# A change to a kernel

A Trainium2 kernel in raw Bass. Each change is traced through the code before it is run; then its result is given, and at the end why.

## The inputs

From the reference program:

~~~python
D_MODEL = 1024
BATCH = 1
SEQ = 1024
DEPTH = 1
CHUNK = 64
Q_BLOCK = 128
MEM_LEN = 256
NORM_EPS = 1e-6
MIX_WIDTH = D_MODEL
MLA_WIDTH = MIX_WIDTH // 2
RWKV_WIDTH = MIX_WIDTH - MLA_WIDTH
MLA_HEADS = 8
MLA_V_DIM = MLA_WIDTH // MLA_HEADS
MLA_NOPE_DIM = MLA_V_DIM
MLA_ROPE_DIM = MLA_NOPE_DIM // 2
MLA_Q_RANK = 3 * D_MODEL // 16
MLA_KV_RANK = D_MODEL // 8
ROPE_THETA = 10000.0
RWKV_HEAD = 64
RWKV_HEADS = RWKV_WIDTH // RWKV_HEAD
DECAY_RANK = 32
ICL_RANK = 32
GATE_RANK = 96
VRES_RANK = 32
GN_EPS = 64e-5
CA_HEADS = 4
CA_HEAD_DIM = D_MODEL // CA_HEADS
D_FF = 4 * D_MODEL
MLA_COLS = MLA_Q_RANK + MLA_KV_RANK + MLA_ROPE_DIM
RWKV_COLS0 = 3 * RWKV_WIDTH + DECAY_RANK + ICL_RANK + GATE_RANK
RWKV_COLS = RWKV_COLS0 + VRES_RANK
IN_COLS0 = MLA_COLS + RWKV_COLS0
IN_COLS = MLA_COLS + RWKV_COLS
kernel_name = "hybrid_mla_rwkv7_stream_encoder"
~~~

The reference program's inputs, by name, type and shape:

~~~text
x: float32 [1, 1024, 1024]
mem: float32 [1, 256, 1024]
positions: int32 [1, 1024]
mix_norm: float32 [1, 1024]
w_in_first: float32 [1024, 2048]
w_in_rest: float32 [0, 1024, 2080]
shift_mu_first: float32 [1696]
shift_mu_rest: float32 [0, 1728]
mla_q_norm: float32 [1, 192]
mla_w_uq: float32 [1, 192, 768]
mla_kv_norm: float32 [1, 128]
mla_w_ukv: float32 [1, 128, 1024]
mla_out_norm: float32 [1, 512]
rwkv_w0: float32 [1, 512]
rwkv_w2: float32 [1, 32, 512]
rwkv_a0: float32 [1, 512]
rwkv_a2: float32 [1, 32, 512]
rwkv_g2: float32 [1, 96, 512]
rwkv_v0: float32 [0, 512]
rwkv_v2: float32 [0, 32, 512]
rwkv_k_k: float32 [1, 512]
rwkv_k_a: float32 [1, 512]
rwkv_r_k: float32 [1, 8, 64]
rwkv_ln_w: float32 [1, 512]
rwkv_ln_b: float32 [1, 512]
w_out: float32 [1, 1024, 1024]
ca_norm: float32 [1, 1024]
mem_norm: float32 [1024]
ca_wq: float32 [1, 1024, 1024]
ca_wkv: float32 [1, 1024, 2048]
ca_wo: float32 [1, 1024, 1024]
mlp_norm: float32 [1, 1024]
mlp_w_up: float32 [1, 1024, 4096]
mlp_w_down: float32 [1, 4096, 1024]
final_norm: float32 [1024]
~~~

## The kernel

This version passes the check below. Parts that the changes do not touch are left out, as marked.

~~~python
from contextlib import ExitStack
import math
import numpy as np
import concourse.bass as bass
from concourse import mybir
F32 = mybir.dt.float32
F32R = mybir.dt.float32r
I32 = mybir.dt.int32
ACT = mybir.ActivationFunctionType
ALU = mybir.AluOpType
AX_X = mybir.AxisListType.X
P = 128
D = 1024
S = 1024
KT = D // P
NW = S // P
HALF = 512
MEM = 256
# ... lines 19 to 21 left out
BLK = 16
# ... lines 23 to 25 left out
MLA_HEADS = 8
PAIRS = 4
CA_HEADS = 4
QR, KVR, ROPE = 192, 128, 32
# ... lines 30 to 36 left out
V_MIX, V_CA, V_MLP, V_FIN, V_MEM, V_MU = 0, 8, 16, 24, 32, 40
# ... lines 38 to 42 left out
C_HO, C_ONE, C_INV, C_SGN, C_NH, C_PI2, C_EM, C_EP = 1920, 1922, 1923, 1924, 1925, 1941, 1942, 1943
# ... lines 44 to 50 stand in the diff
    part, free = i[:, None], i[None, :]
    same = part // CH == free // CH
    c[:, C_ID:C_ID + P] = np.eye(P)
# ... lines 54 to 63 left out
    half = ROPE // 2
# ... lines 65 to 84 left out
        self.sem, self.names, self.n = semaphore, names, len(names)
# ... lines 86 to 88 left out
    def at(self, name, turn=0):
        return (turn + 1) * self.n + self.pos[name]
# ... lines 91 to 94 left out
def build(nc, x_t, mem_t, pos, wall, vecs, con_d, headw, wv_d, lora_d, out_t):
# ... lines 96 to 117 stand in the diff
        vech = sb("vech", [P, 12])
# ... lines 119 to 124 stand in the diff
        def two(b):
            return PS[:, b:b + 2, :].rearrange("p a n -> p (a n)")
# ... lines 127 to 132 stand in the diff
        mK = hs_[:, 2048:3072]
# ... lines 134 to 179 left out
        rST = tmp[:, :, :].rearrange("p a (c h n) -> p (a c) h n", h=2, n=HD)
# ... lines 181 to 202 stand in the diff
        a_stored, a_blocks_loaded, x_blocks_stored = sem("a_stored"), sem("a_blocks_loaded"), sem("x_blocks_stored")
        xx_loaded = [sem(f"xx_loaded{g}") for g in range(NW // 2)]
# ... lines 205 to 213 stand in the diff
        sq_ready = sem("sq_ready")
# ... lines 215 to 230 stand in the diff
                                            "var1", "var", "rstd", "one", "csc", "css", "kr1", "kr2", "kr",
# ... lines 232 to 234 left out
        M_PE = Steps(sem("mla_pe"), ["q", "k", "s0", "s1", "t0"]
# ... lines 236 to 244 left out
        MO_DVE = Steps(sem("mla_out_dve"), ["var", "rstd", "norm", "out"])
# ... lines 246 to 290 left out
        pe_names += ["mean0", "mean1", "vs", "vb0", "vb1", "lg0", "lg1"]
        act_names += ["ysq"]
        dve_names += ["yc0", "yc1", "var", "yn0", "yn1", "yl", "yb", "out0", "out"]
# ... lines 294 to 300 stand in the diff
                                             ([f"s{g + 1}"] if g < 7 else []) + [f"t{g}"]
                                             + ([f"o{g // 2 - 1}"] if g in (2, 4, 6) else [])] + ["o3"])
        C_ACT = Steps(sem("ca_act"), [x for g in range(8) for x in
# ... lines 304 to 333 stand in the diff
            for k in (1, 2):
                sp.dma_start(matrices[k], zeros).then_inc(zeros_stored, 16)
            with sp.Fori(0, PAIRS) as p:
                sp.wait_ge(R_PE.sem, R_PE.at("lg1", p - 1))
                sp.dma_start(lora, lora_d[bass.ds(p, 1)].rearrange("a p n -> (a p) n")).then_inc(lora_loaded, 16)
                sp.wait_ge(M_PE.sem, M_PE.at("k", 2 * p - 1))
                sp.dma_start(headw_sb, headw[bass.ds(p, 1)].rearrange("a p n -> (a p) n")).then_inc(headw_loaded, 16)
                for n in range(4):
                    sp.wait_ge(R_DVE.sem, R_DVE.at(f"al{n}", p))
# ... lines 343 to 346 left out
                sp.dma_start(blocks_in_dram(1), bX).then_inc(x_blocks_stored, 16)
                sp.dma_start(blocks_in_dram(2), bXT).then_inc(x_blocks_stored, 16)
                sp.wait_ge(M_PE.sem, M_PE.at("o7", 2 * p))
                nc.sync.sem_inc(sp_turn, 1)
                sp.wait_ge(x_blocks_stored, 32 * (p + 1))
                for w in range(NW):
                    for k in range(2):
                        sp.dma_start(rXX[w][:, k], window_in_dram(1 + k, w)).then_inc(xx_loaded[w // 2], 16)
            sp.wait_ge(R_DVE.sem, R_DVE.at("out", PAIRS - 1))
# ... lines 356 to 388 stand in the diff
# ... lines 389 to 398 left out
                pool.wait_ge(R_DVE.sem, R_DVE.at("kt", p))
# ... lines 400 to 402 left out
                for w in range(NW):
# ... lines 404 to 408 left out
                    nc.gpsimd.tensor_tensor(
                        rDg[s][0:HD],
                        ident[0:HD, 0:HD].rearrange("p (a b n) -> p a b n", a=1, b=1).broadcast_to([HD, 2, 2, HD]),
                        rWT[:, 2 * w:2 * w + 2].rearrange("p c (h n) -> p c h n", n=1).broadcast_to([HD, 2, 2, HD]),
                        ALU.mult).then_inc(R_POOL.sem, R_POOL.one(f"dg_{w}"))
# ... lines 414 to 425 stand in the diff
                        pool.wait_ge(acc_free, U_O + 2)
                    pool.wait_ge(C_PE.sem, C_PE.at(f"o{2 * a + 1}", i - 1))
                    nc.gpsimd.sem_inc(pool_turn, 1)
                    for k in range(2):
                        nc.gpsimd.tensor_copy(cQh[a][:, k, :], cQ[:, bass.ds(4 * i + (2 * a + k), 1), :].rearrange(
                            "p a t -> p (a t)")).then_inc(ca_stage, 1)
# ... lines 432 to 459 stand in the diff
                    last = nc.tensor.matmul(PS[:, 4, w:w + 1], ssum[:, win(w)], con[:, C_ONE:C_ONE + 1],
# ... lines 461 to 463 left out
                for w in range(NW):
                    last = nc.tensor.matmul(PS[:, 5 + w // 4, P * (w % 4):P * (w % 4) + P],
# ... lines 466 to 476 stand in the diff
                nc.tensor.matmul(PS[:, half, :], con[96:P, C_E1:C_E1 + P], proj[96:P, T_GK, hs], start=True, stop=True)
                last = nc.tensor.matmul(PS[:, 2 + half, :], con[96:P, C_E2:C_E2 + P], proj[96:P, T_GK, hs],
# ... lines 479 to 507 left out
            with pe.Fori(0, PAIRS) as p:
                def halves(k):
                    return slice(HALF * k, HALF * k + HALF)
                def head(hd, between):
# ... lines 512 to 542 left out
                    def turn(q):
# ... lines 544 to 801 left out
                last.then_inc(MO_PE.sem, MO_PE.one("turn"))
            pe.wait_ge(mm_dve, 8)
# ... lines 804 to 806 left out
            pe.wait_ge(mm_dve, 10)
            for w in range(2):
# ... lines 809 to 843 stand in the diff
# ... lines 844 to 846 left out
                    if g >= 2:
                        pe.wait_ge(C_ACT.sem, C_ACT.at(f"e{g - 2}", i))
                    else:
                        pe.wait_ge(C_ACT.sem, C_ACT.at(f"e{g + 6}", i - 1))
# ... lines 851 to 857 left out
                def cturn(g):
                    pe.wait_ge(C_DVE.sem, C_DVE.at(f"p{g}", i))
                    if g >= 2:
                        pe.wait_ge(C_DVE.sem, C_DVE.at(f"c{g - 2}", i))
                    else:
                        pe.wait_ge(C_DVE.sem, C_DVE.at(f"c{g + 6}", i - 1))
                    for k in range(2):
                        for w in range(2):
                            last = nc.tensor.transpose(PS[:, 6 + g % 2, win(2 * k + w)], cP[g % 2][:, w, win(k)], ident)
                    last.then_inc(C_PE.sem, C_PE.one(f"t{g}"))
# ... lines 868 to 876 stand in the diff
                                                    cPT[o % 2][:, k, :], start=(k == 0), stop=(k == 1))
                    last.then_inc(C_PE.sem, C_PE.one(f"o{o}"))
                cscores(0)
                for g in range(8):
# ... lines 881 to 883 left out
                    if g in (2, 4, 6):
# ... lines 885 to 900 stand in the diff
        def _(act):
            for st in (M_ACT, MO_ACT, R_ACT, C_ACT):
                nc.scalar.sem_inc(st.sem, st.n)
            def square(i, src):
                nc.scalar.activation(tmp[:, i % 2, :], src, ACT.Square).then_inc(sq_ready, 1)
# ... lines 906 to 924 stand in the diff
# ... lines 925 to 927 left out
            nc.scalar.activation(mCos, mT[1], ACT.Sin, bias=con[:, C_PI2:C_PI2 + 1], scale=-1.0).then_inc(
# ... lines 929 to 937 left out
            with act.Fori(0, PAIRS) as p:
# ... lines 939 to 970 left out
                def during_first(q):
                    if q == "qk":
                        for k in range(2):
                            act.wait_ge(R_PE.sem, R_PE.at(f"lw{k}", p))
                            nc.scalar.sem_inc(act_turn, 1)
                            nc.scalar.activation(rT1[:, halves(k)], PS[:, 7, :], ACT.Tanh, bias=par(0),
                                                 scale=0.5).then_inc(R_ACT.sem, R_ACT.one(f"tw{k}"))
                    if q == 0:
                        for k in range(2):
                            act.wait_ge(R_PE.sem, R_PE.at(f"la{k}", p))
                            nc.scalar.sem_inc(act_turn, 1)
                            nc.scalar.activation(rK[:, halves(k)], PS[:, 7, :], ACT.Tanh, bias=par(4),
                                                 scale=0.5).then_inc(R_ACT.sem, R_ACT.one(f"ta{k}"))
# ... lines 984 to 1041 left out
                        nc.scalar.activation(rT1, rY, ACT.Square).then_inc(R_ACT.sem, R_ACT.one("ysq"))
# ... lines 1043 to 1103 stand in the diff
                    if g >= 2:
# ... lines 1105 to 1107 left out
                    for w in range(2):
                        c = 2 * g + w
                        e = nc.scalar.activation(cP[g % 2][:, w, :], PS[:, 4 + g % 2, MEM * w:MEM * w + MEM], ACT.Exp,
                                                 bias=cBias[:, c:c + 1], scale=CA_SCALE, accum_out=cSum[:, c:c + 1])
                    e.then_inc(C_ACT.sem, C_ACT.one(f"e{g}"))
# ... lines 1113 to 1134 stand in the diff
            nc.vector.sem_inc(acc_free, 2)
            nc.vector.sem_inc(hid_ready, 2)
            for st in (M_DVE, MO_DVE, R_DVE, C_DVE):
                nc.vector.sem_inc(st.sem, st.n)
            def norm(n):
                dve.wait_ge(nsum_ready, n + 1)
                nc.vector.tensor_scalar(small[:, 0:8], PS[:, 4, 0:NW], 1.0 / D, EPS, ALU.mult, ALU.add).then_inc(
# ... lines 1142 to 1162 stand in the diff
                    nc.vector.tensor_copy(ssum[:, :], tmp[:, 0, :]).then_inc(sq_added, 1)
                else:
                    dve.wait_ge(sq_added, kt)
                    nc.vector.tensor_tensor(ssum[:, :], ssum[:, :], tmp[:, kt % 2, :], ALU.add).then_inc(sq_added, 1)
            dve.wait_ge(vec_loaded, 16)
            nc.vector.tensor_scalar(omu[:, :], vec[:, V_MU:V_MU + 16], -1.0, 1.0, ALU.mult, ALU.add).then_inc(vec_made, 1)
# ... lines 1169 to 1182 stand in the diff
                                                   ALU.mult, ALU.add).then_inc(acc_free, 1)
# ... lines 1184 to 1238 left out
            with dve.Fori(0, PAIRS) as p:
# ... lines 1240 to 1345 left out
                        r(nc.vector.tensor_tensor(rK, rT1, rWi, ALU.mult), "kt")
# ... lines 1347 to 1360 left out
                def substitute(columns):
                    for j in columns:
                        shape = [P, BLK - 1 - j, j + 1]
# ... lines 1364 to 1447 left out
                def mo(ins, name):
                    ins.then_inc(MO_DVE.sem, MO_DVE.one(name))
                    dve.wait_ge(MO_DVE.sem, MO_DVE.at(name, p))
# ... lines 1451 to 1455 left out
                mo(nc.vector.tensor_tensor(o_all, o_all, mSt.rearrange("p (a n) -> p a n", n=1).broadcast_to(
# ... lines 1457 to 1481 stand in the diff
            dve.wait_ge(mm_pe, 1)
            nc.vector.tensor_scalar(small[:, 32:34], PS[:, 4, 0:2], 1.0 / D, EPS, ALU.mult, ALU.add).then_inc(mm_dve, 1)
            dve.wait_ge(mm_act, 2)
# ... lines 1485 to 1515 stand in the diff
                def own(name):
                    dve.wait_ge(C_DVE.sem, C_DVE.at(name, i))
# ... lines 1518 to 1524 left out
                def normalise(g):
                    cols = slice(2 * g, 2 * g + 2)
                    dve.wait_ge(C_ACT.sem, C_ACT.at(f"e{g}", i))
# ... lines 1528 to 1531 left out
                def copy_cpt(g):
                    dve.wait_ge(C_PE.sem, C_PE.at(f"t{g}", i))
# ... lines 1534 to 1545 stand in the diff
                    if g < 7:
# ... lines 1547 to 1584 stand in the diff
                nc.vector.scalar_tensor_tensor(proj[:, kt, :], H[:, kt, :], vec[:, V_FIN + kt:V_FIN + kt + 1], two(5),
# ... lines 1586 to 1600 left out
    at = mla + 3 * rw
# ... lines 1602 to 1641 left out
def kernel(**inputs):
# ... lines 1643 to 1646 left out
    for name, a in layout(**inputs).items():
        a = np.ascontiguousarray(a)
        arrays[f"in_{name}_dram"] = a
        args.append(nc.dram_tensor(f"in_{name}_dram", a.shape, mybir.dt.from_np(a.dtype), kind="ExternalInput").ap())
    args.append(nc.dram_tensor("out_0_dram", (KT, P, S), F32, kind="ExternalOutput").ap())
# ... lines 1652 to 1654 left out
~~~

## The check

Each version is built for the chip and then run in the instruction-level simulator with its race detector on. The run must end, and the outputs must be finite and agree with the reference within bounds. A version can fail by a data race, a semaphore race, a deadlock, NaN or inf, wrong values, a read of memory that it has not written, or a refusal by the build. The simulator fills memory that was never written with NaN and refuses most reads of bytes that still belong to an earlier tile.

## Change 1, to the kernel above

~~~diff
--- before.py
+++ after.py
@@ -44,7 +44,7 @@
 NCON = 1944
 U_IN, U_OUT, U_MK, U_MV, U_Q, U_O, U_MLP = 0, 16, 24, 32, 40, 48, 56
 UNITS = U_MLP + 64
-MEM_UNITS = U_Q - U_MK
+RING = 4
 def constants():
     c = np.zeros((P, NCON), np.float32)
     i = np.arange(P)
@@ -96,22 +96,13 @@
     with ExitStack() as ctx:
         def sb(name, shape, dt=F32):
             return ctx.enter_context(nc.sbuf_tensor(name, shape, dt))
-        def overlay(*specs):
-            made, size = [], 0
-            for name, shape, dt in specs:
-                with nc.sbuf_tensor(name, shape, dt) as t:
-                    made.append(t)
-                size = max(size, int(np.prod(shape[1:])))
-            sb(specs[0][0] + "_place", [P, size])
-            return made
         def sem(name):
             return ctx.enter_context(nc.semaphore(name))
-        xn, sa = overlay(("xn", [P, KT, 2, S], F32R), ("sa", [P, 16384], F32))
-        proj, hid, sbx, memr = overlay(("proj", [P, 16, S], F32), ("hid", [P, KT, 2, S], F32R),
-                                       ("sbx", [P, 16384], F32), ("memr", [P, 16384], F32R))
+        sa = sb("sa", [P, 16384])
+        proj = sb("proj", [P, 16, S])
         H = sb("H", [P, KT, S])
-        wraw, sc_w = overlay(("wraw", [P, 2, KT * P], F32), ("sc_w", [P, 2048], F32))
-        wsp, sc_s = overlay(("wsp", [P, 2, KT, 2, P], F32R), ("sc_s", [P, 4096], F32))
+        sc_w = sb("sc_w", [P, 2048])
+        sc_s = sb("sc_s", [P, 4096])
         con = sb("con", [P, NCON])
         vec = sb("vec", [P, NV])
         omu = sb("omu", [P, 16])
@@ -119,6 +110,7 @@
         small = sb("small", [P, 128])
         tmp = sb("tmp", [P, 2, S])
         ssum = sb("ssum", [P, S])
+        small_mem = sb("mem_sum", [P, MEM])[:, :]
         mOsq = sb("o_squares", [P, HD])[:, :]
         ident = con[:, C_ID:C_ID + P]
         PS = ctx.enter_context(nc.psum_tensor("PS", [P, 8, HALF], F32))
@@ -127,6 +119,10 @@
         def win(w):
             return slice(P * w, P * w + P)
         hs_ = H[:, :, :].rearrange("p k t -> p (k t)")
+        sbx = proj[:, :, :].rearrange("p k t -> p (k t)")
+        xn = sa[:, 0:8192].rearrange("p (k t) -> p k t", k=KT)
+        hid = proj[:, 0:KT, :]
+        ring = sc_s[:, :].rearrange("p (b k n) -> p b k n", b=RING, k=KT)
         mV = sa[:, 12288:16384].rearrange("p (w n) -> p w n", w=NW)
         mO = hs_[:, 0:1024].rearrange("p (w n) -> p w n", w=NW)
         mQ = hs_[:, 1024:2048]
@@ -181,22 +177,21 @@
         rWT = small[0:HD, 32:64].rearrange("p (c h) -> p c h", h=2)
         def mixed(t):
             return proj[:, T_K + t if t < 4 else T_R + t - 4, :]
-        cQ = sbx[:, 0:8192].rearrange("p (k t) -> p k t", k=KT)
         cMem = sbx[:, 0:2048].rearrange("p (k t) -> p k t", k=KT)
         cMt = sbx[:, 2048:4096].rearrange("p (k t) -> p k t", k=KT)
-        cMs = sbx[:, 16128:16384]
-        cK = sbx[:, 8192:10240].rearrange("p (k t) -> p k t", k=KT)
-        cV = sbx[:, 10240:12288].rearrange("p (k t) -> p k t", k=2)
-        memn = memr[:, 12288:16384].rearrange("p (k a t) -> p k a t", k=KT, a=2)
-        cVT = [sbx[:, 4096 + MEM * n:4096 + MEM * n + MEM] for n in range(2)]
-        cVh = [sbx[:, 12288 + 512 * n:12800 + 512 * n].rearrange("p (k n) -> p k n", k=2) for n in range(2)]
-        cP = [sbx[:, 13312 + 512 * n:13824 + 512 * n].rearrange("p (w n) -> p w n", w=2) for n in range(2)]
-        cPT = [sbx[:, 14336 + 1024 * n:15360 + 1024 * n].rearrange("p (k q) -> p k q", k=2) for n in range(2)]
-        cQh = [tmp[:, :, :], sa[:, 14336:16384].rearrange("p (k t) -> p k t", k=2)]
+        cV = sbx[:, 2048:4096].rearrange("p (k t) -> p k t", k=2)
+        memn = sbx[:, 12288:14336].rearrange("p (k t) -> p k t", k=KT)
+        cK = sbx[:, 14336:16384].rearrange("p (k t) -> p k t", k=KT)
+        cQ = sa[:, 8192:16384].rearrange("p (k t) -> p k t", k=KT)
+        cMs = small_mem
+        cVh = [sbx[:, 4096 + 512 * n:4608 + 512 * n].rearrange("p (k n) -> p k n", k=2) for n in range(2)]
+        cP = [sbx[:, 5120 + 512 * n:5632 + 512 * n].rearrange("p (w n) -> p w n", w=2) for n in range(2)]
+        cPT = [sbx[:, 6144 + 1024 * n:7168 + 1024 * n].rearrange("p (k q) -> p k q", k=2) for n in range(2)]
+        cQh = [sbx[:, 8192 + 2048 * n:10240 + 2048 * n].rearrange("p (k t) -> p k t", k=2) for n in range(2)]
         cMax, cBias, cSum, cInv = (small[:, 16 * n:16 * n + 16] for n in range(4))
         con_loaded, vec_loaded = sem("con_loaded"), sem("vec_loaded")
         x_loaded = [sem(f"x_loaded{k}") for k in range(KT)]
-        raw_loaded = [sem("raw_loaded0"), sem("raw_loaded1")]
+        w_loaded = [sem(f"w_loaded{b}") for b in range(RING)]
         pos_loaded, wv_loaded, headw_loaded = sem("pos_loaded"), sem("wv_loaded"), sem("headw_loaded")
         lora_loaded, mem_loaded = sem("lora_loaded"), sem("mem_loaded")
         zeros_made, zeros_stored = sem("zeros_made"), sem("zeros_stored")
@@ -205,9 +200,6 @@
         sp_turn = sem("sp_turn")
         stored = sem("stored")
         vec_made = sem("vec_made")
-        w_split = sem("w_split")
-        w_head = sem("w_head")
-        mem_head, mem_split = sem("mem_head"), sem("mem_split")
         acc_ready = sem("acc_ready")
         acc_free = sem("acc_free")
         proj_part = sem("proj_part")
@@ -215,16 +207,11 @@
         sq_added = sem("sq_added")
         nsum_ready, var_ready, std_ready, rstd_ready, nb_ready = (
             sem("nsum_ready"), sem("var_ready"), sem("std_ready"), sem("rstd_ready"), sem("nb_ready"))
-        scaled = sem("scaled")
-        head_ready = sem("head_ready")
         xn_ready = sem("xn_ready")
-        h_added = sem("h_added")
         ssum_zero = sem("ssum_zero")
         pool_turn = sem("pool_turn")
         act_turn = sem("act_turn")
-        relu_ready, hsq_ready, hhead_ready, hid_ready = (
-            sem("relu_ready"), sem("hsq_ready"), sem("hhead_ready"), sem("hid_ready"))
-        ca_hi, ca_lo = sem("ca_hi"), sem("ca_lo")
+        hid_ready = sem("hid_ready")
         out_scaled = sem("out_scaled")
         MP_ACT = Steps(sem("mla_pre_act"), ["sq1", "sq2", "sq3", "sin", "cos", "std"] + [f"v{w}" for w in range(NW)])
         MP_DVE = Steps(sem("mla_pre_dve"), ["posf", "ang", "turns", "m1", "r1", "m2", "r2", "clamp", "abs",
@@ -294,7 +281,6 @@
         pool_names += ["gpow"]
         R_PE, R_ACT, R_DVE, R_POOL = (Steps(sem("rwkv_pe"), pe_names), Steps(sem("rwkv_act"), act_names),
                                       Steps(sem("rwkv_dve"), dve_names), Steps(sem("rwkv_pool"), pool_names))
-        vt_copied, vt_turned = sem("vt_copied"), sem("vt_turned")
         mm_act, mm_dve, mm_pe = sem("mem_act"), sem("mem_dve"), sem("mem_pe")
         ca_stage = sem("ca_stage")
         C_PE = Steps(sem("ca_pe"), ["s0"] + [x for g in range(8) for x in
@@ -304,30 +290,28 @@
                                       [f"e{g}"] + ([f"h{g // 2 - 1}"] if g in (3, 5, 7) else [])] + ["h3"])
         C_DVE = Steps(sem("ca_dve"), ["m0", "b0"] + [x for g in range(8) for x in
                                                      [f"r{g}", f"p{g}"] + ([f"m{g + 1}", f"b{g + 1}"] if g < 7 else [])
-                                                     + ([f"c{g - 1}"] if g else [])
-                                                     + ([f"l{g // 2 - 2}"] if g in (4, 6) else [])]
-                      + ["c7", "l2", "l3"])
+                                                     + ([f"c{g - 1}"] if g else [])]
+                      + ["c7"])
         STEPS = (MP_ACT, MP_DVE, MP_PE, MO_PE, MO_ACT, MO_DVE, M_PE, M_ACT, M_DVE, R_PE, R_ACT, R_DVE, R_POOL, C_PE, C_ACT, C_DVE)
-        def by_pool(u):
-            return u - MEM_UNITS if u >= U_Q else u
+        def done(u):
+            return u + RING + 1
+        def freed(u):
+            return u + 3
         block = ctx.enter_context(nc.Block())
         @block.sync
         def _(sp):
             def weights(u0, n):
-                with sp.Fori(0, n // 2) as i:
-                    for k in range(2):
-                        if U_MK + 2 <= u0 <= U_Q + 1:
-                            sp.wait_ge(mem_split, 2 * i + (u0 - U_MK - 1 + k))
-                        else:
-                            sp.wait_ge(w_split, 2 * i + (by_pool(u0) + k + 1))
-                        sp.dma_start(wraw[:, k, :], wall[bass.ds(2 * i + (u0 + k), 1)].rearrange(
-                            "a p n -> (a p) n")).then_inc(raw_loaded[k], 16)
+                with sp.Fori(0, n // RING) as i:
+                    for b in range(RING):
+                        sp.wait_ge(acc_ready, RING * i + done(u0 + b - RING))
+                        sp.dma_start(ring[:, b], wall[bass.ds(RING * i + (u0 + b), 1)].rearrange(
+                            "a p (k n) -> (a p) k n", k=KT)).then_inc(w_loaded[b], 16)
             for kt in range(KT):
                 sp.dma_start(H[:, kt, :], x_t[kt]).then_inc(x_loaded[kt], 16)
             sp.dma_start(vec[:, :], vecs).then_inc(vec_loaded, 16)
             sp.dma_start(con[:, :], con_d).then_inc(con_loaded, 16)
             weights(U_IN, 16)
-            sp.wait_ge(acc_ready, U_OUT + 2)
+            sp.wait_ge(acc_ready, done(U_OUT - 1))
             sp.dma_start(posi, pos.broadcast_to([P, S])).then_inc(pos_loaded, 16)
             sp.dma_start(wv_sb, wv_d).then_inc(wv_loaded, 16)
             sp.wait_ge(zeros_made, 1)
@@ -356,33 +340,17 @@
             sp.wait_ge(MO_DVE.sem, MO_DVE.at("out", PAIRS - 1))
             sp.wait_ge(M_PE.sem, M_PE.at("o7", MLA_HEADS - 1))
             sp.dma_start(cMem, mem_t.rearrange("k p t -> p k t")).then_inc(mem_loaded, 16)
-            weights(U_OUT, 2)
+            weights(U_OUT, RING)
             for kt in range(KT):
-                sp.wait_ge(xn_ready, KT + kt + 1)
                 sp.dma_start(H[:, kt, :], x_t[kt]).then_inc(x_loaded[kt], 16)
-            weights(U_OUT + 2, U_MK - U_OUT)
-            weights(U_MK + 2, MEM_UNITS)
-            weights(U_Q + 2, UNITS - U_Q - 2)
+            weights(U_OUT + RING, UNITS - U_OUT - RING)
             for kt in range(KT):
                 sp.wait_ge(out_scaled, kt + 1)
                 sp.dma_start(out_t[kt], proj[:, kt, :]).then_inc(stored, 16)
             sp.wait_ge(stored, 16 * KT)
         @block.gpsimd
         def _(pool):
-            def split_weights(u0, n):
-                with pool.Fori(0, n // 2) as i:
-                    for k in range(2):
-                        raw = wraw[:, k, :].rearrange("p (k n) -> p k n", k=KT)
-                        pool.wait_ge(raw_loaded[k], 16 * (i + (u0 // 2 + 1)))
-                        pool.wait_ge(acc_ready, 2 * i + (u0 + k + 1))
-                        nc.gpsimd.sem_inc(pool_turn, 1)
-                        nc.gpsimd.tensor_copy(wsp[:, k, :, 0, :], raw).then_inc(w_head, 1)
-                        pool.wait_ge(w_head, 2 * i + (by_pool(u0) + k + 1))
-                        nc.gpsimd.tensor_tensor(wsp[:, k, :, 1, :], raw, wsp[:, k, :, 0, :].bitcast(F32),
-                                                ALU.subtract).then_inc(w_split, 1)
-            nc.gpsimd.sem_inc(w_split, 2)
             nc.gpsimd.sem_inc(R_POOL.sem, R_POOL.n)
-            split_weights(U_IN, 16)
             with pool.Fori(0, PAIRS) as p:
                 pool.wait_ge(R_DVE.sem, R_DVE.at("kkm", p))
                 nc.gpsimd.tensor_tensor(rSt[:, 16:32], rSt[:, 0:16], con[:, C_NH:C_NH + 16],
@@ -414,12 +382,7 @@
                 pool.wait_ge(R_DVE.sem, R_DVE.at("var", p))
                 nc.gpsimd.tensor_tensor(rSt[:, 16:32], rSt[:, 0:16], con[:, C_NH:C_NH + 16],
                                         ALU.pow).then_inc(R_POOL.sem, R_POOL.one("gpow"))
-            pool.wait_ge(R_PE.sem, R_PE.at("lg1", PAIRS - 1))
-            pool.wait_ge(M_PE.sem, M_PE.at("k", MLA_HEADS - 1))
-            split_weights(U_OUT, U_MK - U_OUT)
-            split_weights(U_Q, U_O - U_Q)
             pool.wait_ge(acc_free, U_Q + 4)
-            pool.wait_ge(xn_ready, 3 * KT)
             with pool.Fori(0, CA_HEADS // 2) as i:
                 for a in range(2):
                     if a == 1:
@@ -432,28 +395,30 @@
                     for k in range(2):
                         nc.gpsimd.tensor_copy(cVh[a][:, k, :], cV[:, k, bass.ds(512 * i + 256 * a, 256)]).then_inc(
                             ca_stage, 1)
-            split_weights(U_O, UNITS - U_O)
         @block.tensor
         def _(pe):
-            nc.tensor.sem_inc(acc_ready, 2)
+            nc.tensor.sem_inc(acc_ready, RING)
             for st in (M_PE, MO_PE, R_PE, C_PE):
                 nc.tensor.sem_inc(st.sem, st.n)
             def gemm(u0, n, src, ready):
-                with pe.Fori(0, n // 2) as i:
-                    for k in range(2):
-                        unit(2 * i + (u0 + k), k, src, ready, u0 >= U_Q)
-            def unit(u, k, src, ready, after_memory=True):
-                pe.wait_ge(w_split, u + (3 - MEM_UNITS if after_memory else 3))
+                with pe.Fori(0, n // RING) as i:
+                    for b in range(RING):
+                        unit(RING * i + (u0 + b), i + u0 // RING, b, src, ready)
+            def unit(u, turn, b, src, ready):
+                k = b % 2
+                pe.wait_ge(w_loaded[b], 16 * (turn + 1))
                 pe.wait_ge(acc_free, u + 1)
                 for kt in range(KT):
                     ready(kt)
-                    for a, b in ((0, 0), (0, 1), (1, 0)):
-                        for half in range(2):
-                            last = nc.tensor.matmul(
-                                PS[:, 2 * k + half, :], wsp[:, k, kt, a, :],
-                                src[:, kt, b, HALF * half:HALF * half + HALF],
-                                start=(kt == 0 and (a, b) == (0, 0)), stop=(kt == KT - 1 and a == 1))
+                    for half in range(2):
+                        last = nc.tensor.matmul(PS[:, 2 * k + half, :], ring[:, b, kt, :],
+                                                src(kt)[:, HALF * half:HALF * half + HALF],
+                                                start=(kt == 0), stop=(kt == KT - 1))
                 last.then_inc(acc_ready, 1)
+            def of_xn(kt):
+                return xn[:, kt, :]
+            def of_hid(kt):
+                return hid[:, kt, :]
             def norm(n):
                 pe.wait_ge(sq_added, KT * (n + 1))
                 for w in range(NW):
@@ -466,11 +431,11 @@
                                             small[:, 16 + w:17 + w].broadcast_to([P, P]), ident,
                                             start=True, stop=True)
                 last.then_inc(nb_ready, 1)
-            def split_ready(n):
+            def xn_at(n):
                 return lambda kt: pe.wait_ge(xn_ready, KT * n + kt + 1)
             pe.wait_ge(con_loaded, 16)
             norm(0)
-            gemm(U_IN, 16, xn, split_ready(0))
+            gemm(U_IN, 16, of_xn, xn_at(0))
             pe.wait_ge(acc_free, U_OUT + 2)
             for half in range(2):
                 hs = slice(HALF * half, HALF * half + HALF)
@@ -809,35 +774,31 @@
                 last = nc.tensor.matmul(PS[:, 7, P * w + 64:P * w + 64 + P], small[:, 36 + w:37 + w].broadcast_to([P, P]),
                                         ident, start=True, stop=True)
             last.then_inc(mm_pe, 1)
-            gemm(U_OUT, 8, xn, split_ready(1))
-            with pe.Fori(0, 4) as i:
-                for k in range(2):
-                    pe.wait_ge(mem_split, 2 * i + (k + 1))
-                    pe.wait_ge(acc_free, 2 * i + (U_MK + k + 1))
-                    pe.wait_ge(mm_dve, 10 + 2 * KT)
+            def mixed_ready(kt):
+                if kt == 0:
+                    pe.wait_ge(R_DVE.sem, R_DVE.at("out", PAIRS - 1))
+                    pe.wait_ge(MO_DVE.sem, MO_DVE.at("out", PAIRS - 1))
+            gemm(U_OUT, 8, mixed, mixed_ready)
+            pe.wait_ge(mm_dve, 10 + KT)
+            with pe.Fori(0, 2) as i:
+                for b in range(RING):
+                    pe.wait_ge(w_loaded[b], 16 * (i + (U_MK // RING + 1)))
+                    pe.wait_ge(acc_free, RING * i + (U_MK + b + 1))
                     for kt in range(KT):
-                        for a, b in ((0, 0), (0, 1), (1, 0)):
-                            last = nc.tensor.matmul(PS[:, 2 * k, 0:MEM], wsp[:, k, kt, a, :], memn[:, kt, b, :],
-                                                    start=(kt == 0 and (a, b) == (0, 0)), stop=(kt == KT - 1 and a == 1))
+                        last = nc.tensor.matmul(PS[:, 2 * (b % 2), 0:MEM], ring[:, b, kt, :], memn[:, kt, :],
+                                                start=(kt == 0), stop=(kt == KT - 1))
                     last.then_inc(acc_ready, 1)
             norm(1)
-            def turn_values(u):
-                pe.wait_ge(vt_copied, u + 1)
-                for t in range(2):
-                    last = nc.tensor.transpose(PS[:, 2 * (u % 2) + 1, win(t)], cVT[u % 2][:, win(t)], ident)
-                last.then_inc(vt_turned, 1)
-            for u in range(8):
-                pe.wait_ge(mem_split, 8 + u + 1)
-                pe.wait_ge(acc_free, U_MV + u + 1)
-                for kt in range(KT):
-                    for a, b in ((0, 0), (0, 1), (1, 0)):
-                        last = nc.tensor.matmul(PS[:, 2 * (u % 2), 0:MEM], wsp[:, u % 2, kt, a, :], memn[:, kt, b, :],
-                                                start=(kt == 0 and (a, b) == (0, 0)), stop=(kt == KT - 1 and a == 1))
-                last.then_inc(acc_ready, 1)
-                if u >= 1:
-                    turn_values(u - 1)
-            turn_values(7)
-            gemm(U_Q, 8, xn, split_ready(2))
+            with pe.Fori(0, 2) as i:
+                for b in range(RING):
+                    pe.wait_ge(w_loaded[b], 16 * (i + (U_MV // RING + 1)))
+                    pe.wait_ge(acc_free, RING * i + (U_MV + b + 1))
+                    for t in range(2):
+                        for kt in range(KT):
+                            last = nc.tensor.matmul(PS[:, 2 * (b % 2), win(t)], memn[:, kt, win(t)], ring[:, b, kt, :],
+                                                    start=(kt == 0), stop=(kt == KT - 1))
+                    last.then_inc(acc_ready, 1)
+            gemm(U_Q, 8, of_xn, xn_at(1))
             pe.wait_ge(acc_free, U_O + 2)
             with pe.Fori(0, CA_HEADS // 2) as i:
                 def cscores(g):
@@ -868,9 +829,9 @@
                 def cvalues(o):
                     pe.wait_ge(C_DVE.sem, C_DVE.at(f"c{2 * o + 1}", i))
                     if o >= 2:
-                        pe.wait_ge(C_DVE.sem, C_DVE.at(f"l{o - 2}", i))
+                        pe.wait_ge(C_ACT.sem, C_ACT.at(f"h{o - 2}", i))
                     else:
-                        pe.wait_ge(C_DVE.sem, C_DVE.at(f"l{o + 2}", i - 1))
+                        pe.wait_ge(C_ACT.sem, C_ACT.at(f"h{o + 2}", i - 1))
                     for m in range(2):
                         for k in range(2):
                             last = nc.tensor.matmul(PS[:, 2 * (o % 2) + m, :], cVh[o // 2][:, k, win(m)],
@@ -885,16 +846,16 @@
                         cvalues(g // 2 - 1)
                 cvalues(3)
             def ca_ready(kt):
-                pe.wait_ge(C_DVE.sem, C_DVE.at("l3", 1))
-            gemm(U_O, 8, xn, ca_ready)
+                pe.wait_ge(C_ACT.sem, C_ACT.at("h3", 1))
+            gemm(U_O, 8, of_xn, ca_ready)
             norm(2)
             with pe.Fori(0, 4) as c:
-                with pe.Fori(0, 4) as i:
-                    for k in range(2):
-                        unit(16 * c + 2 * i + (U_MLP + k), k, xn, split_ready(3))
-                with pe.Fori(0, 4) as i:
-                    for k in range(2):
-                        unit(16 * c + 2 * i + (U_MLP + 8 + k), k, hid,
+                with pe.Fori(0, 2) as i:
+                    for b in range(RING):
+                        unit(16 * c + RING * i + (U_MLP + b), 4 * c + i + U_MLP // RING, b, of_xn, xn_at(2))
+                with pe.Fori(0, 2) as i:
+                    for b in range(RING):
+                        unit(16 * c + RING * i + (U_MLP + 8 + b), 4 * c + i + (U_MLP + 8) // RING, b, of_hid,
                              lambda kt: pe.wait_ge(hid_ready, 8 * c + kt + 3))
             norm(3)
         @block.scalar
@@ -906,19 +867,14 @@
             def norm(n):
                 act.wait_ge(var_ready, n + 1)
                 nc.scalar.activation(small[:, 8:16], small[:, 0:8], ACT.Sqrt).then_inc(std_ready, 1)
-            def heads(n):
-                for kt in range(KT):
-                    act.wait_ge(scaled, KT * n + kt + 1)
-                    nc.scalar.copy(xn[:, kt, 0, :], tmp[:, kt % 2, :]).then_inc(head_ready, 1)
             for kt in range(KT):
                 act.wait_ge(x_loaded[kt], 16)
                 if kt >= 2:
                     act.wait_ge(sq_added, kt - 1)
                 square(kt, H[:, kt, :])
             norm(0)
-            heads(0)
             act.wait_ge(acc_free, U_OUT + 2)
-            act.wait_ge(acc_ready, U_OUT + 2)
+            act.wait_ge(acc_ready, done(U_OUT - 1))
             nc.scalar.activation(mQ, proj[:, T_CQ, :], ACT.Square).then_inc(MP_ACT.sem, MP_ACT.one("sq1"))
             nc.scalar.activation(mK[0:HD], proj[0:HD, T_CQWA, :], ACT.Square).then_inc(MP_ACT.sem, MP_ACT.one("sq2"))
             nc.scalar.activation(mP[0], proj[:, T_CKV, :], ACT.Square).then_inc(MP_ACT.sem, MP_ACT.one("sq3"))
@@ -1043,61 +999,37 @@
                 head(1, during_second)
                 act.wait_ge(MO_DVE.sem, MO_DVE.at("var", p))
                 nc.scalar.activation(mSt, mSt, ACT.Sqrt).then_inc(MO_ACT.sem, MO_ACT.one("std"))
-            for kt in range(KT):
-                act.wait_ge(R_DVE.sem, R_DVE.at("out", PAIRS - 1))
-                act.wait_ge(MO_DVE.sem, MO_DVE.at("out", PAIRS - 1))
-                nc.scalar.copy(xn[:, kt, 0, :], mixed(kt)).then_inc(head_ready, 1)
             act.wait_ge(mem_loaded, 16)
             nc.scalar.activation(cMt, cMem, ACT.Square).then_inc(mm_act, 1)
             def residual_squares(u0, n):
                 with act.Fori(0, 4) as i:
                     for k in range(2):
-                        act.wait_ge(h_added, 2 * i + (u0 + k + 1))
+                        act.wait_ge(acc_free, 2 * i + freed(u0 + k))
                         act.wait_ge(sq_added, 2 * i + (KT * n + k - 1))
                         square(k, H[:, bass.ds(2 * i + k, 1), :].rearrange("p a t -> p (a t)"))
             act.wait_ge(mm_dve, 9)
             nc.scalar.activation(small[:, 34:36], small[:, 32:34], ACT.Sqrt).then_inc(mm_act, 1)
-            for kt in range(KT):
-                act.wait_ge(mm_dve, 10 + kt + 1)
-                nc.scalar.copy(memn[:, kt, 0, :], cMt[:, kt, :]).then_inc(mm_act, 1)
-            def value_columns(u):
-                act.wait_ge(acc_ready, U_MV + u + 3)
-                nc.scalar.copy(cVT[u % 2], PS[:, 2 * (u % 2), 0:MEM]).then_inc(vt_copied, 1)
-            def value_rows(u):
-                act.wait_ge(vt_turned, u + 1)
-                nc.scalar.copy(cV[:, :, win(u)], PS[:, 2 * (u % 2) + 1, 0:MEM].rearrange(
-                    "p (t n) -> p t n", t=2)).then_inc(acc_free, 1)
-            residual_squares(0, 1)
+            residual_squares(U_OUT, 1)
             with act.Fori(0, 4) as i:
                 for k in range(2):
-                    act.wait_ge(acc_ready, 2 * i + (U_MK + k + 3))
+                    act.wait_ge(acc_ready, 2 * i + done(U_MK + k))
                     nc.scalar.copy(cK[:, bass.ds(2 * i + k, 1), :].rearrange("p a t -> p (a t)"),
                                    PS[:, 2 * k, 0:MEM]).then_inc(acc_free, 1)
             norm(1)
-            for kt in range(KT):
-                act.wait_ge(scaled, KT + kt + 1)
-                nc.scalar.copy(xn[:, kt, 0, :], tmp[:, kt % 2, :]).then_inc(head_ready, 1)
-                act.wait_ge(raw_loaded[kt % 2], 16 * ((U_MV + kt) // 2 + 1))
-                act.wait_ge(acc_ready, U_MV + kt + 1)
-                nc.scalar.copy(wsp[:, kt % 2, :, 0, :], wraw[:, kt % 2, :].rearrange(
-                    "p (k n) -> p k n", k=KT)).then_inc(mem_head, 1)
-                if kt >= 1:
-                    value_columns(kt - 1)
-                if kt >= 2:
-                    value_rows(kt - 2)
-            value_columns(7)
-            value_rows(6)
-            value_rows(7)
+            for u in range(8):
+                act.wait_ge(acc_ready, done(U_MV + u))
+                nc.scalar.copy(cV[:, :, win(u)], PS[:, 2 * (u % 2), 0:MEM].rearrange(
+                    "p (t n) -> p t n", t=2)).then_inc(acc_free, 1)
             with act.Fori(0, 4) as i:
                 for k in range(2):
-                    act.wait_ge(acc_ready, 2 * i + (U_Q + k + 3))
+                    act.wait_ge(acc_ready, 2 * i + done(U_Q + k))
                     nc.scalar.copy(cQ[:, bass.ds(2 * i + k, 1), :].rearrange("p a t -> p (a t)"),
                                    two(2 * k)).then_inc(acc_free, 1)
             with act.Fori(0, CA_HEADS // 2) as i:
                 def cheads(o):
                     act.wait_ge(C_PE.sem, C_PE.at(f"o{o}", i))
                     half = HALF * (o % 2)
-                    nc.scalar.copy(xn[:, bass.ds(4 * i + 2 * (o // 2), 2), 0, half:half + HALF],
+                    nc.scalar.copy(xn[:, bass.ds(4 * i + 2 * (o // 2), 2), half:half + HALF],
                                    PS[:, 2 * (o % 2):2 * (o % 2) + 2, :]).then_inc(C_ACT.sem, C_ACT.one(f"h{o}"))
                 for g in range(8):
                     act.wait_ge(C_DVE.sem, C_DVE.at(f"b{g}", i))
@@ -1113,22 +1045,15 @@
                     if g in (3, 5, 7):
                         cheads(g // 2 - 1)
                 cheads(3)
-            residual_squares(8, 2)
+            residual_squares(U_O, 2)
             norm(2)
-            heads(2)
-            def hidden(c):
+            with act.Fori(0, 4) as c:
                 with act.Fori(0, 4) as i:
                     for k in range(2):
-                        n = 8 * c + 2 * i
-                        act.wait_ge(acc_ready, 16 * c + 2 * i + (U_MLP + k + 3))
-                        act.wait_ge(hid_ready, n + (k + 1))
-                        nc.scalar.activation(tmp[:, k, :], two(2 * k), ACT.Relu).then_inc(relu_ready, 1)
-                        act.wait_ge(hsq_ready, n + (k + 1))
-                        nc.scalar.copy(hid[:, bass.ds(2 * i + k, 1), 0, :].rearrange("p a t -> p (a t)"),
-                                       tmp[:, k, :]).then_inc(hhead_ready, 1)
-            with act.Fori(0, 4) as c:
-                hidden(c)
-            residual_squares(40, 3)
+                        act.wait_ge(acc_ready, 16 * c + 2 * i + done(U_MLP + k))
+                        act.wait_ge(hid_ready, 8 * c + 2 * i + (k + 1))
+                        nc.scalar.activation(tmp[:, k, :], two(2 * k), ACT.Relu).then_inc(acc_free, 1)
+            residual_squares(UNITS - 8, 3)
             norm(3)
         @block.vector
         def _(dve):
@@ -1142,21 +1067,11 @@
                     var_ready, 1)
                 dve.wait_ge(std_ready, n + 1)
                 nc.vector.reciprocal(small[:, 16:24], small[:, 8:16]).then_inc(rstd_ready, 1)
-            def scale_and_split(n, pas, gain, between=lambda kt: None):
-                def rest(kt):
-                    dve.wait_ge(head_ready, KT * pas + kt + 1)
-                    nc.vector.tensor_tensor(xn[:, kt, 1, :], tmp[:, kt % 2, :], xn[:, kt, 0, :].bitcast(F32),
-                                            ALU.subtract).then_inc(xn_ready, 1)
+            def scale(n, gain):
                 dve.wait_ge(nb_ready, n + 1)
                 for kt in range(KT):
-                    if kt >= 2:
-                        dve.wait_ge(xn_ready, KT * pas + kt - 1)
-                    nc.vector.scalar_tensor_tensor(tmp[:, kt % 2, :], H[:, kt, :], vec[:, gain + kt:gain + kt + 1],
-                                                   two(5), ALU.mult, ALU.mult).then_inc(scaled, 1)
-                    if kt >= 1:
-                        rest(kt - 1)
-                    between(kt)
-                rest(KT - 1)
+                    nc.vector.scalar_tensor_tensor(xn[:, kt, :], H[:, kt, :], vec[:, gain + kt:gain + kt + 1],
+                                                   two(5), ALU.mult, ALU.mult).then_inc(xn_ready, 1)
             for kt in range(KT):
                 dve.wait_ge(sq_ready, kt + 1)
                 if kt == 0:
@@ -1169,14 +1084,14 @@
             nc.vector.tensor_scalar(vech[:, 0:8], vec[:, V_W0:V_W0 + 8], 0.5, None, ALU.mult).then_inc(vec_made, 1)
             nc.vector.tensor_scalar(vech[:, 8:12], vec[:, V_KA:V_KA + 4], 0.5, None, ALU.mult).then_inc(vec_made, 1)
             norm(0)
-            scale_and_split(0, 0, V_MIX)
+            scale(0, V_MIX)
             dve.wait_ge(vec_made, 3)
             with dve.Fori(0, 8) as i:
                 for k in range(2):
                     u = 2 * i + k
                     cur = proj[:, bass.ds(u, 1), :].rearrange("p a t -> p (a t)")
                     rest = proj[:, bass.ds(u, 1), 1:S].rearrange("p a t -> p (a t)")
-                    dve.wait_ge(acc_ready, u + 3)
+                    dve.wait_ge(acc_ready, u + done(0))
                     nc.vector.tensor_scalar(cur, two(2 * k), omu[:, bass.ds(u, 1)], None, ALU.mult).then_inc(proj_part, 1)
                     dve.wait_ge(proj_part, u + 1)
                     nc.vector.scalar_tensor_tensor(rest, two(2 * k)[:, 0:S - 1], vec[:, bass.ds(u + V_MU, 1)], rest,
@@ -1457,25 +1372,19 @@
                     [P, 16, HD]), ALU.mult), "norm")
                 dve.wait_ge(MO_PE.sem, MO_PE.at("turn", p))
                 mo(nc.vector.tensor_scalar(tile(T_K), two(4), par(V_ON), None, ALU.mult), "out")
-            for kt in range(KT):
-                dve.wait_ge(head_ready, KT + kt + 1)
-                nc.vector.tensor_tensor(xn[:, kt, 1, :], mixed(kt), xn[:, kt, 0, :].bitcast(F32),
-                                        ALU.subtract).then_inc(xn_ready, 1)
             dve.wait_ge(mm_act, 1)
             nc.vector.tensor_copy(cMs, cMt[:, 0, :]).then_inc(mm_dve, 1)
             for kt in range(1, KT):
                 dve.wait_ge(mm_dve, kt)
                 nc.vector.tensor_tensor(cMs, cMs, cMt[:, kt, :], ALU.add).then_inc(mm_dve, 1)
-            def residual(u0, j0, n):
+            def residual(u0, n):
                 nc.vector.memset(ssum[:, :], 0.0).then_inc(ssum_zero, 1)
                 dve.wait_ge(ssum_zero, n)
                 with dve.Fori(0, 4) as i:
                     for k in range(2):
                         tile = H[:, bass.ds(2 * i + k, 1), :].rearrange("p a t -> p (a t)")
-                        dve.wait_ge(acc_ready, 2 * i + (u0 + k + 3))
-                        nc.vector.tensor_tensor(tile, two(2 * k), tile, ALU.add).then_inc(h_added, 1)
-                        dve.wait_ge(h_added, 2 * i + (j0 + k + 1))
-                        nc.vector.sem_inc(acc_free, 1)
+                        dve.wait_ge(acc_ready, 2 * i + done(u0 + k))
+                        nc.vector.tensor_tensor(tile, two(2 * k), tile, ALU.add).then_inc(acc_free, 1)
                         dve.wait_ge(sq_ready, 2 * i + (KT * n + k + 1))
                         dve.wait_ge(sq_added, 2 * i + (KT * n + k))
                         nc.vector.tensor_tensor(ssum[:, :], ssum[:, :], tmp[:, k, :], ALU.add).then_inc(sq_added, 1)
@@ -1485,31 +1394,13 @@
             nc.vector.reciprocal(small[:, 36:38], small[:, 34:36]).then_inc(mm_dve, 1)
             dve.wait_ge(mm_pe, 2)
             for kt in range(KT):
-                nc.vector.scalar_tensor_tensor(cMt[:, kt, :], cMem[:, kt, :], vec[:, V_MEM + kt:V_MEM + kt + 1],
+                nc.vector.scalar_tensor_tensor(memn[:, kt, :], cMem[:, kt, :], vec[:, V_MEM + kt:V_MEM + kt + 1],
                                                PS[:, 7, 64:64 + MEM], ALU.mult, ALU.mult).then_inc(mm_dve, 1)
             for kt in range(KT):
-                dve.wait_ge(mm_act, 2 + kt + 1)
-                nc.vector.tensor_tensor(memn[:, kt, 1, :], cMt[:, kt, :], memn[:, kt, 0, :].bitcast(F32),
-                                        ALU.subtract).then_inc(mm_dve, 1)
-            for kt in range(KT):
                 dve.wait_ge(x_loaded[kt], 32)
-            residual(U_OUT, 0, 1)
-            with dve.Fori(0, 4) as i:
-                for k in range(2):
-                    raw = wraw[:, k, :].rearrange("p (k n) -> p k n", k=KT)
-                    dve.wait_ge(raw_loaded[k], 16 * (i + (U_MK // 2 + 1)))
-                    dve.wait_ge(acc_ready, 2 * i + (U_MK + k + 1))
-                    nc.vector.tensor_copy(wsp[:, k, :, 0, :], raw).then_inc(mem_head, 1)
-                    dve.wait_ge(mem_head, 2 * i + (k + 1))
-                    nc.vector.tensor_tensor(wsp[:, k, :, 1, :], raw, wsp[:, k, :, 0, :].bitcast(F32),
-                                            ALU.subtract).then_inc(mem_split, 1)
-            def value_weights(kt):
-                raw = wraw[:, kt % 2, :].rearrange("p (k n) -> p k n", k=KT)
-                dve.wait_ge(mem_head, 8 + kt + 1)
-                nc.vector.tensor_tensor(wsp[:, kt % 2, :, 1, :], raw, wsp[:, kt % 2, :, 0, :].bitcast(F32),
-                                        ALU.subtract).then_inc(mem_split, 1)
+            residual(U_OUT, 1)
             norm(1)
-            scale_and_split(1, 2, V_CA, value_weights)
+            scale(1, V_CA)
             with dve.Fori(0, CA_HEADS // 2) as i:
                 def c(ins, name):
                     ins.then_inc(C_DVE.sem, C_DVE.one(name))
@@ -1534,12 +1425,6 @@
                     j = g % 4
                     c(nc.vector.tensor_copy(cPT[j // 2][:, :, 256 * (j % 2):256 * (j % 2) + 256],
                                             PS[:, 6 + g % 2, :].rearrange("p (k n) -> p k n", k=2)), f"c{g}")
-                def crest(o):
-                    dve.wait_ge(C_ACT.sem, C_ACT.at(f"h{o}", i))
-                    half = HALF * (o % 2)
-                    dst = xn[:, bass.ds(4 * i + 2 * (o // 2), 2), :, half:half + HALF]
-                    c(nc.vector.tensor_tensor(dst[:, :, 1, :], PS[:, 2 * (o % 2):2 * (o % 2) + 2, :],
-                                              dst[:, :, 0, :].bitcast(F32), ALU.subtract), f"l{o}")
                 crow_max(0)
                 for g in range(8):
                     normalise(g)
@@ -1547,38 +1432,25 @@
                         crow_max(g + 1)
                     if g:
                         copy_cpt(g - 1)
-                    if g in (4, 6):
-                        crest(g // 2 - 2)
                 copy_cpt(7)
-                crest(2)
-                crest(3)
-            residual(U_O, 8, 2)
+            residual(U_O, 2)
             norm(2)
-            scale_and_split(2, 3, V_MLP)
+            scale(2, V_MLP)
             def hidden(c):
                 with dve.Fori(0, 4) as i:
                     for k in range(2):
-                        n = 8 * c + 2 * i
-                        dve.wait_ge(relu_ready, n + (k + 1))
-                        nc.vector.tensor_tensor(tmp[:, k, :], tmp[:, k, :], tmp[:, k, :], ALU.mult).then_inc(
-                            hsq_ready, 1)
-                        nc.vector.sem_inc(acc_free, 1)
-                        dve.wait_ge(hhead_ready, n + (k + 1))
-                        dve.wait_ge(hsq_ready, n + (k + 1))
-                        dst = hid[:, bass.ds(2 * i + k, 1), :, :].rearrange("p a b t -> p (a b) t")
-                        nc.vector.tensor_tensor(dst[:, 1, :], tmp[:, k, :], dst[:, 0, :].bitcast(F32),
-                                                ALU.subtract).then_inc(hid_ready, 1)
+                        dve.wait_ge(acc_free, 16 * c + 2 * i + freed(U_MLP + k))
+                        nc.vector.tensor_tensor(hid[:, bass.ds(2 * i + k, 1), :].rearrange("p a t -> p (a t)"),
+                                                tmp[:, k, :], tmp[:, k, :], ALU.mult).then_inc(hid_ready, 1)
             with dve.Fori(0, 3) as c:
                 hidden(c)
                 with dve.Fori(0, 4) as i:
                     for k in range(2):
                         tile = H[:, bass.ds(2 * i + k, 1), :].rearrange("p a t -> p (a t)")
-                        dve.wait_ge(acc_ready, 16 * c + 2 * i + (U_MLP + 8 + k + 3))
-                        nc.vector.tensor_tensor(tile, two(2 * k), tile, ALU.add).then_inc(h_added, 1)
-                        dve.wait_ge(h_added, 8 * c + 2 * i + (16 + k + 1))
-                        nc.vector.sem_inc(acc_free, 1)
+                        dve.wait_ge(acc_ready, 16 * c + 2 * i + done(U_MLP + 8 + k))
+                        nc.vector.tensor_tensor(tile, two(2 * k), tile, ALU.add).then_inc(acc_free, 1)
             hidden(3)
-            residual(UNITS - 8, 40, 3)
+            residual(UNITS - 8, 3)
             norm(3)
             dve.wait_ge(nb_ready, 4)
             for kt in range(KT):
~~~

### Trace

1. The diff in order.
 - `MEM_UNITS` goes; `RING = 4`.
 - The overlays become plain F32 `sa`, `proj`, `sc_w`, `sc_s`; `small_mem` is new; `xn` is sa[0:8192], `hid` is proj tiles 0 to 7, `ring` is `sc_s` as 4 buffers.
 - The cross-attention views move inside `sbx` and `sa`.
 - `raw_loaded` becomes `w_loaded[4]`; the split semaphores, `h_added`, `relu_ready`, `vt_*` go.
 - The "l" steps leave `C_DVE`; `done(u)=u+5` and `freed(u)=u+3` arrive.
 - SP loads weights straight into the ring; Pool loses its splits; PE runs one F32 product per half, mixes straight from `proj`, and forms V rows directly.
 - ACT frees PSUM in cK, cV, cQ and Relu; DVE drops the low parts and puts `acc_free` on the residual adds.

2. Ring counts. PE starts `acc_ready` at 4, so unit u done gives u+5, which is `done(u)`. SP before unit u waits for `done(u-4)` = u+1: units 0 to 3 need 1 to 4, given at once; unit 4 needs 5, unit 0 done; unit 119 needs 120, unit 115 done. PE waits `w_loaded[b]` at 16*(turn+1), and one buffer has one DMA in flight because the next needs the reader done. For U_MLP+8 at c=0, turn is 16 and unit 64 is the 17th on b=0: 272. This closes.

3. Who owns `sc_s` before U_OUT's first loads? SP waits for R_DVE "out", MO_DVE "out" and "o7" before `weights(U_OUT, RING)`. The removed Pool waits "lg1" and "k" remain only through those. M_PE "k" precedes "o7" in PE order; the lines that tie "lg1" to "out" are left out. The H reload loses its `xn_ready` wait but follows the same three waits.

4. Does the output gemm read tiles being overwritten? `mixed` reads T_K.. and T_R.. tiles; DVE writes `memn` in tiles 12 and 13 after mm_pe 2, before `gemm(U_OUT...)` ends. Tile numbers stand in left-out lines, so this stays undecided. cK (tiles 14 and 15) is written only after unit 24, and Pool's cVh after `acc_free` 44, both past the gemm. cV covers `cMt`, whose last reader is DVE's `cMs` sum, earlier than the mm_dve 18 that gates MK.

5. Counts of mm_dve: 8 sums, variance, reciprocal, 8 `memn` writes give 18, equal to `10 + KT`. `cMs` in its own tensor is written by the copy first. Closed.

6. `acc_free` starts at 2; unit u waits u+1, meaning `freed(u-2)`. It is a plain count, so it names a unit only if increments come in unit order. DVE frees 0 to 23. Could ACT free 24 before DVE frees 23? ACT runs `residual_squares(U_OUT, 1)` before the cK loop, and its last trip waits `2*3 + freed(17)` = 26, which only DVE's add of unit 23 completes. Closed by that wait.

7. ACT frees 24 to 47 in its own order. DVE's add of unit 48 needs unit 48 done, and that needs C_ACT "h3" of i=1, later on ACT than every cQ copy. ACT's Relu of unit 56 needs unit 56, which needs `xn_ready` 17, written by DVE after all of `residual(U_O, 2)`. Both boundaries close.

8. Inside the MLP, ACT frees 56 to 63 in the Relu and DVE frees 64 to 71 in the adds. Could DVE free 64 before ACT frees 63? Unit 64 waits `hid_ready` up to 10 over kt=0..7, so all eight squares, each after `acc_free` of its Relu. Ordered.

9. Next boundary, c=0 to c=1: could ACT free 72 before DVE frees 71? Unit 72 waits `w_loaded`, `acc_free` 73 (`freed(70)`), and `xn_ready` 24, long met. The ACT Relu of unit 72 waits only
 `act.wait_ge(acc_ready, 16 * c + 2 * i + done(U_MLP + k))` = 77 and
 `act.wait_ge(hid_ready, 8 * c + 2 * i + (k + 1))` = 9, met by 7 squares of c=0.
 Neither names DVE's add of unit 71, which itself waits only for `done(71)` = 76. So the DVE increment for 71 and the ACT increment for 72 are unordered.

10. Effect: with 0 to 70 freed, `acc_free` is 73. Either increment makes it 74. PE's unit 73 waits `acc_free` 74, meant as `freed(71)`, then writes banks 2 and 3 with start, while DVE may still be reading unit 71 from `two(2)`. The wait can be met by different increments. Engines run independently, so the length of unit 72's matmuls gives no order.

11. Does something removed carry this before? In the old text DVE made every MLP increment: `nc.vector.sem_inc(acc_free, 1)` followed the square on the same queue, so 71 always came before 72. The move to the Relu's `.then_inc(acc_free, 1)` removes that. The same holds from unit 87 to 88 and 103 to 104. The last boundary, 111 to 112, is like step 8, ordered by `hid_ready`.

12. Would DVE's own wait repair it? `hidden(1)` waits `freed(72)` = 75 after its add of 71 on the same queue; that orders DVE and not PE's wait at 74.

13. The rest. Relu over `tmp` waits `hid_ready` j+1, meaning square j-2 done, its last reader. `hid` for c=1 is written after DVE's add of 71, past PE's last read. `cvalues` waits "h" of o-2 or o+2, the only reader left of banks 0 to 3, and "h0" comes before "o2" is needed. Plain F32 products go to PSUM with at most 512 columns; SBUF use falls. No cycle appears: PE `norm(1)` precedes MV, and ACT `norm(1)` precedes the cV copies.

14. Weighing: the unordered pair on `acc_free` exists on every schedule, since no line orders ACT's 72 after DVE's 71. In the usual timing DVE finishes 71 during unit 72, so values would come out right and bank 2 would not actually be hit; what a detector sees is a wait for 74 that either increment can satisfy. The PSUM overwrite is the consequence, ranked second; the tile placement of step 4 stays unseen. The forecast is a semaphore race in the MLP loop.

Verdict before the run: it fails with a semaphore race (chance of passing: 10 in 100).

### Result

The version failed with a semaphore race.

~~~text
SemaphoreRace: Activation (I-4026) increments semaphore 132:acc_free from 74 to 75 and is not ordered after PE (I-2923)'s wait for it >= 74, which can be met by DVE (I-5708) (incremented it to 74) and also by this update: on hardware the wait may pass after either.
~~~

## Trying a fix

Step 9 already found this: DVE's 74 is the add of unit 71, Activation's 75 is the Relu of unit 72, and PE's wait is unit 73's `u + 1`. The Relu needs DVE's 74 before its own increment. The same gap precedes units 88 and 104, so one wait per MLP chunk serves.

~~~diff
--- before.py
+++ after.py
@@ -1049,4 +1049,5 @@
             norm(2)
             with act.Fori(0, 4) as c:
+                act.wait_ge(acc_free, 16 * c + freed(U_MLP - 1))
                 with act.Fori(0, 4) as i:
                     for k in range(2):
~~~

The new wait is for 58, 74, 90 and 106, so each chunk's first Relu follows DVE's last add of the chunk before. The increment to 75 then comes after every one that PE's 74 counts. DVE's add of unit 71 needs only `acc_ready` 76 and nothing of unit 72, so no cycle arises; 58 is already met by `residual_squares(U_O, 2)`. Remaining risk is a fault past unit 72 that the run did not reach. Chance of passing: 88 in 100.

The patched version passed the check.

The pass confirms that the pair on `acc_free` is gone and that no fault lay behind it under the check; the patched version was not run on a chip. The patch cures the fault: at unit 72 the Relu, and so its release, waits for DVE's release of 71. It keeps the whole change and gives up only the freedom for a chunk's first Relu to precede DVE's last add of the chunk before. "DVE's add of unit 71 needs only `acc_ready` 76" holds for its own wait; queue order also puts the squares of `hidden(0)` before it.

## Why change 1 failed

The rule: an increment that a wait did not count is safe when it is ordered after the wait, or after the increments that the wait counted. Activation's release of unit 72 was ordered after neither. Before the change DVE made every MLP increment of `acc_free`, so its queue order protected the count.

A chip could be harmed (not run). Unit 73 writes banks 2 and 3, which DVE may still be reading for unit 71. The Trainium skill's PSUM page says such an overlap raises `PSUM_COLLISION` and returns wrong data. It needs a late DVE add, so harm is possible but not certain.

The trace in hindsight. The forecast before the first run was right. Steps 9 and 10 decided it, and their numbers recount correctly.

Step 13 is false where it says "SBUF use falls". The new plain tensors have the sizes of the old overlays, and `mem_sum` adds 256 F32 values, so use rises by 1,024 bytes per partition.

Steps 3 and 4 rested on left-out lines; the patched version, with the same placement, passed the simulator, which settles them there only. Step 14's usual timing is a guess. The PSUM overwrite that it ranks second is closed in the patched version by the same wait.

To carry over. When increments of a counting semaphore move from one engine to another, look at each hand-over between the engines. For every wait that does not count the second engine's first increment, check that this increment is ordered after the wait or after the increments that the wait counts.
